# A change to a kernel

A Trainium2 kernel in raw Bass. Each change is traced through the code before it is run; then its result is given, and at the end why.

## The inputs

From the reference program:

~~~python
D_MODEL = 1024
BATCH = 1
SEQ = 256
DEPTH = 2
D_FF = 4 * D_MODEL
NORM_EPS = 1e-6
N_EVEN = (DEPTH + 1) // 2
N_ODD = DEPTH // 2
GDN_HEADS = 8
GDN_HEAD_DIM = 64
GDN_WIDTH = GDN_HEADS * GDN_HEAD_DIM
GDN_CONV = 4
GDN_CHUNK = 64
SC_WIDTH = D_MODEL - GDN_WIDTH
SC_CONV = 3
EVEN_IN = 4 * GDN_WIDTH + 2 * GDN_HEADS + 3 * SC_WIDTH
NSA_HEADS = 16
NSA_HEAD_DIM = D_MODEL // NSA_HEADS
NSA_KV_GROUPS = 4
NSA_HPG = NSA_HEADS // NSA_KV_GROUPS
NSA_KV_WIDTH = NSA_KV_GROUPS * NSA_HEAD_DIM
CMP_BLOCK = 32
CMP_STRIDE = 16
CMP_HIDDEN = 256
SEL_BLOCK = 64
N_SELECT = 16
WINDOW = 512
Q_BLOCK = 128
ODD_IN = NSA_HEADS * NSA_HEAD_DIM + 6 * NSA_KV_WIDTH + 3 * NSA_HEADS
ROPE_THETA = 500000.0
ROPE_DIM = NSA_HEAD_DIM // 4
N_A = DEPTH // 2
N_B = DEPTH - N_A
D_FF_2 = ((8 * D_MODEL // 3 + 127) // 128) * 128
FFN_RES_SCALE = 0.5
D_A = 2 * D_MODEL
CHUNK = 128
SGU_GROUPS = 8
SGU_GROUP_DIM = D_A // SGU_GROUPS
SB_HEADS = 16
SB_HEAD_DIM = D_MODEL // SB_HEADS
SB_KV_HEADS = 4
def setup_inputs(seed=0):
    out = dict(first_inputs(seed))
    for name, value in second_inputs(seed + 1).items():
        if name != "x":
            out[name + "_2"] = value
    return out
def setup_inputs(seed=0):
    import zlib
    import numpy as np
    out = dict(_drawn_inputs(seed))
    spreads = {}
    factors = {'mix_norm': 3.625,
     'mlp_norm': 12.65,
     'final_norm': 4.569,
     'ev_o_norm': 41.98,
     'od_cmp_pos': 17.961,
     'ffn_norm_2': 3.967,
     'mix_norm_2': 4.007,
     'a_ln_g_2': 35.484,
     'a_ln_b_2': 34.894,
     'a_b_s_2': 4.92,
     'kv_norm_2': 21.305,
     'final_norm_2': 8.404}
    for name, (base, spread) in spreads.items():
        noise = np.random.default_rng([zlib.crc32(name.encode()), seed]).standard_normal(out[name].shape)
        drawn = base * np.exp(spread * noise) if base else spread * noise
        out[name] = jnp.asarray(drawn.astype(out[name].dtype))
    for name, factor in factors.items():
        out[name] = (out[name] * factor).astype(out[name].dtype)
    return out
~~~

## The kernel

This version passes the check below. Parts that the changes do not touch are left out, as marked.

~~~python
from contextlib import ExitStack
import concourse.bass as bass
from concourse import mybir
F32 = mybir.dt.float32
F32R = mybir.dt.float32r
ACT = mybir.ActivationFunctionType
ALU = mybir.AluOpType
AXX = mybir.AxisListType.X
P = 128
T = 256
TT = T // P
D = 1024
DK = D // P
NB = 512
PK = 4
PANEL = PK * NB
# ... lines 17 to 19 left out
EPS = 1e-6
# ... lines 21 to 43 left out
        self.panel, self.block = panel, block
def lay_out_products(layers):
    owner = {"ev": "mix0", "od": "mix1"}
    out, panel, block = {}, 0, 0
# ... lines 48 to 78 left out
    for level in range(1, 7):
        half = 1 << (level - 1)
# ... lines 81 to 103 left out
def build(nc, dram, layers=LAYERS):
    prod, panels = lay_out_products(layers)
# ... lines 106 to 138 left out
    with ExitStack() as ctx:
# ... lines 140 to 156 left out
        w_hi = sb("w_hi", [P, 2, PANEL], F32R)
        w_lo = sb("w_lo", [P, 2, PANEL], F32R)
        x_sb = sb("x_sb", [P, TT, D])
        h_both = sb("h_both", [P, 2, DK, T], F32R)
        h_hi, h_lo = h_both[:, 0, :, :], h_both[:, 1, :, :]
# ... lines 162 to 206 left out
        gd_kz = view("gd_kz", [P, TT, NB], 74 * KB)
# ... lines 208 to 210 left out
        gd_sq = view("gd_sq", [P, TT, NB], 88 * KB)
# ... lines 212 to 215 left out
        gd_o = view("gd_o", [P, TT, NB], 8 * KB)
# ... lines 217 to 227 left out
        gd_qss = view("gd_qss", [P, 2, TT, 8], par_at + 1920)
        gd_gc = view("gd_gc", [P, T], 88 * KB)
        gd_ro = view("gd_ro", [P, TT, 3, 8], par_at + 2048)
# ... lines 231 to 271 left out
        ps = ctx.enter_context(nc.psum_tensor("ps", [P, 8, NB], F32))
        acc = [[ps[:, 2 * b + t, :] for t in range(TT)] for b in range(2)]
# ... lines 274 to 280 left out
        hi_ready = sem("hi_ready")
        lo_ready = sem("lo_ready")
        w_used = sem("w_used")
# ... lines 284 to 334 left out
        gd_ybl = sem("gd_ybl")
# ... lines 336 to 346 left out
        gd_kvs = sem("gd_kvs")
# ... lines 348 to 365 left out
        gd_wts = sem("gd_wts")
# ... lines 367 to 374 left out
        gd_of = sem("gd_of")
        gd_oq = sem("gd_oq")
        gd_or = sem("gd_or")
        gd_on = sem("gd_on")
        gd_zn = sem("gd_zn")
# ... lines 380 to 441 left out
        if "mix0" in layers:
            read["ev_in"], read["ev_out"] = (gd_in, 0, TT), (x_ready, at["mix0"][1], TT)
# ... lines 444 to 451 left out
        block = ctx.enter_context(nc.Block())
        mixers = [a for a in layers if a in ("mix0", "mix1", "sb")]
# ... lines 454 to 460 left out
        def y_banks(layer, tt=0):
            before = sum(TT * (1 if a == "mix0" else 2) for a in mixers[:mixers.index(layer)])
            return before + tt * (1 if layer == "mix0" else 2)
# ... lines 464 to 469 left out
                return 4 + par
            return 7 if par and u in (0, 1, 5, 7, 8, 9) else 6
        def parts_until(u):
            return sum(ns_parts[:u + 1])
# ... lines 474 to 480 stand in the diff
        def _(sp):
            def load(slot, panel, wait_lo):
                if wait_lo is not None:
                    sp.wait_ge(lo_ready, wait_lo)
# ... lines 485 to 493 left out
            for q in range(2, min(RING, panels)):
# ... lines 495 to 497 left out
            turns = (panels - RING) // RING
# ... lines 499 to 502 left out
            for q in range(RING + RING * max(turns, 0), panels):
                load(q % RING, q, 2 * (q - RING) + 2)
            for half in range(2):
                cols = slice(half * NB, (half + 1) * NB)
# ... lines 507 to 512 left out
        def _(pe):
            def multiply(q, b, bs, i, j, a_hi, a_lo, k_at=0, halves=(0, 1)):
                panel = q.panel + q.per * b + j
                slot = (q.panel + q.per * bs + j) % 2
                nk = min(PK, q.kt - PK * j)
# ... lines 518 to 520 left out
                for s in halves:
# ... lines 522 to 528 left out
                    pe.wait_ge(hi_ready, 2 * panel + s + 1)
                    for kk in range(s * half, (s + 1) * half):
                        k = PK * j + kk
                        hi = w_hi[:, slot, kk * NB:(kk + 1) * NB]
# ... lines 533 to 536 left out
                    pe.wait_ge(lo_ready, 2 * panel + s + 1)
                    for kk in range(s * half, (s + 1) * half):
                        k = PK * j + kk
                        lo = w_lo[:, slot, kk * NB:(kk + 1) * NB]
# ... lines 541 to 544 left out
                if 1 in halves:
                    done.then_inc(w_used, 1)
            def multiply_turned(q, b, bs, halves=(0, 1)):
# ... lines 548 to 550 left out
                for s in halves:
# ... lines 552 to 558 left out
                    pe.wait_ge(hi_ready, 2 * panel + s + 1)
# ... lines 560 to 563 left out
                for s in halves:
                    pe.wait_ge(lo_ready, 2 * panel + s + 1)
# ... lines 566 to 569 left out
                if 1 in halves:
                    done.then_inc(w_used, 1)
            def multiply_by_tile(q, b, first_j, a_hi, a_lo):
                bank = acc[(q.block + b) % 2]
                for tt in range(TT):
                    rows = slice(tt * P, (tt + 1) * P)
                    for j in range(first_j, q.per):
# ... lines 577 to 579 left out
                        for s in range(2):
                            if tt == 0:
                                pe.wait_ge(hi_ready, 2 * panel + s + 1)
                            for kk in range(s * half, (s + 1) * half):
                                hi = w_hi[:, panel % 2, kk * NB:(kk + 1) * NB]
                                pe.matmul(bank[tt], a_hi[:, PK * j + kk, rows], hi, start=False, stop=False)
                                pe.matmul(bank[tt], a_lo[:, PK * j + kk, rows], hi, start=False, stop=False)
                            if tt == 0:
                                pe.wait_ge(lo_ready, 2 * panel + s + 1)
                            for kk in range(s * half, (s + 1) * half):
                                lo = w_lo[:, panel % 2, kk * NB:(kk + 1) * NB]
                                done = pe.matmul(bank[tt], a_hi[:, PK * j + kk, rows], lo, start=False,
                                                 stop=(PK * j + kk == q.kt - 1))
                        if tt == 1:
                            done.then_inc(w_used, 1)
# ... lines 595 to 647 left out
            def hidden_layer(layer, f_count):
# ... lines 649 to 665 left out
                for b in range(down.blocks):
                    for j in range(down.per):
                        if b == 0:
                            pe.wait_ge(t_lo, t0 + min(PK * (j + 1), down.kt) // f_count)
# ... lines 670 to 688 left out
            def out_product(layer, q):
                for b in range(q.blocks):
                    for j in range(q.per):
                        if b == 1 and j == 1 and early_norm(layer):
                            norm_batch(early_norm(layer), 0)
                        if b == 0:
                            pe.wait_ge(y_lo, y_banks(layer, TT) - (1 if j == 0 and layer != "mix0" else 0))
                        multiply(q, b, b, 0, j, h_hi, h_lo)
            def transpose_y(layer, tt, src, tiles=8, bank=4):
                n = y_before(layer) + tt
                pe.wait_ge(y_tm, n + 1)
                for f in range(tiles):
                    done = pe.transpose(ps[:, bank + f // 4, f % 4 * P:(f % 4 + 1) * P],
                                        src[:, f * P:(f + 1) * P], ident)
                done.then_inc(y_tps, 1)
            def spatial_gating():
                q, out = prod["sgu_in"], prod["sgu_out"]
                t0 = at["sgu"][0] + 2
                def mix(pair):
                    if pair == 2:
                        pe.wait_ge(sgu_in, TT * q.blocks)
                    elif pair:
                        pe.wait_ge(sgu_s, TT * pair)
# ... lines 712 to 741 left out
            def out_part(layer, out, i, s, parts=(0, 1)):
# ... lines 743 to 745 left out
                pe.wait_ge(hi_ready, 2 * panel + s + 1)
                for kk in parts:
                    k = 2 * i + kk
                    hi = w_hi[:, panel % 2, (2 * s + kk) * NB:(2 * s + kk + 1) * NB]
# ... lines 750 to 754 left out
                pe.wait_ge(lo_ready, 2 * panel + s + 1)
                for kk in parts:
                    k = 2 * i + kk
                    lo = w_lo[:, panel % 2, (2 * s + kk) * NB:(2 * s + kk + 1) * NB]
# ... lines 759 to 762 left out
                if 1 in parts:
                    if s == 1:
                        done.then_inc(w_used, 1)
# ... lines 766 to 869 left out
            def delta_rule():
                q, out = prod["ev_in"], prod["ev_out"]
                tiles = ((0, 0), (1, 1), (0, 1), (1, 0))
                def half(c):
                    return slice(64 * c, 64 * c + 64)
                def block_t(n):
                    pe.wait_ge(gd_in, TT * (n + 1))
                    if n == 0:
                        pe.wait_ge(t_lo, at["mix0"][0] + 2)
# ... lines 879 to 952 left out
                def value_solutions(tt):
# ... lines 954 to 957 left out
                    for u in range(8):
                        par, pair = u // 4, u % 4
                        h, at_col = 2 * pair + par, (4 * tt + pair) * 64
                        for c in range(2):
                            done = pe.matmul(ps[half(c), 6 + par, at_col:at_col + 64], gd_xt[half(c), tt, u, :],
                                             gd_v[half(c), tt, h * 64:(h + 1) * 64], start=(tt == 0 and pair == 0), stop=True,
                                             skip_group_check=True)
                    done.then_inc(gd_up, 1)
                def key_solutions(tt):
                    pe.wait_ge(gd_iv, TT * 5)
                    for pair in range(4):
                        at_col = (4 * tt + pair) * 64
                        for c, par in tiles:
                            h = 2 * pair + par
                            done = pe.matmul(ps[half(par), 4 + c, at_col:at_col + 64], gd_kg[half(c), tt, h * 64:(h + 1) * 64],
                                             gd_xt[half(c), tt, 4 * par + pair, :], start=(tt == 0 and pair == 0), stop=True,
                                             skip_group_check=True)
                    done.then_inc(gd_wp, 1)
                def from_state(n):
                    tt, c = n // 2, n % 2
                    if n:
                        pe.wait_ge(gd_st, n)
                        pe.wait_ge(gd_wts, tt + 1)
                        for pair in range(4):
                            for par in range(2):
                                at_col = (4 * tt + pair) * 64
                                done = pe.matmul(ps[half(c), 6 + par, at_col:at_col + 64], gd_wt[half(par), tt, c, pair, :],
                                                 gd_s[half(par), pair, :], start=False, stop=True, skip_group_check=True)
# ... lines 986 to 990 left out
                    for pair in range(4):
                        for par in range(2):
                            at_col = (4 * tt + pair) * 64
                            toks = slice(tt * P + 64 * c, tt * P + 64 * c + 64)
                            done = pe.matmul(ps[half(c), 2 + par, at_col:at_col + 64], gd_c[half(par), 4 + pair, toks],
                                             gd_s[half(par), pair, :], start=(tt == 0 and pair == 0), stop=True, skip_group_check=True)
                    done.then_inc(gd_qs, 1)
                def from_values(n):
                    tt, c = n // 2, n % 2
                    pe.wait_ge(gd_vs, n + 1)
                    if n < 3:
# ... lines 1002 to 1008 stand in the diff
                    for u in range(8):
                        h = 2 * (u % 4) + u // 4
# ... lines 1011 to 1016 stand in the diff
                    for s in halves:
                        pe.wait_ge(hi_ready, 2 * panel + s + 1)
                        for kk in (2 * s, 2 * s + 1):
                            k = PK * j + kk
                            hi = w_hi[:, panel % 2, kk * NB:(kk + 1) * NB]
                            for tt in range(TT):
                                rows = slice(tt * P, (tt + 1) * P)
                                bank = acc[(out.block + b) % 2][tt]
                                pe.matmul(bank, h_hi[:, k, rows], hi, start=(k == 0), stop=False)
                                pe.matmul(bank, h_lo[:, k, rows], hi, start=False, stop=False)
                        pe.wait_ge(lo_ready, 2 * panel + s + 1)
                        for kk in (2 * s, 2 * s + 1):
                            k = PK * j + kk
                            lo = w_lo[:, panel % 2, kk * NB:(kk + 1) * NB]
                            for tt in range(TT):
                                rows = slice(tt * P, (tt + 1) * P)
                                bank = acc[(out.block + b) % 2][tt]
                                done = pe.matmul(bank, h_hi[:, k, rows], lo, start=False, stop=(k == DK - 1))
                    if 1 in halves:
                        done.then_inc(w_used, 1)
                enter("mix0", q)
# ... lines 1038 to 1078 left out
                for level in range(2, 7):
                    for tt in range(TT):
                        level_p(level, tt)
                    for tt in range(TT):
                        level_x(level, tt)
                value_solutions(0)
                value_solutions(1)
                key_solutions(0)
# ... lines 1087 to 1104 stand in the diff
                if early_norm("mix0"):
                    norm_batch(early_norm("mix0"), 0)
                out_panel(3, (1,))
            def sparse_attention():
                q, out = prod["od_in"], prod["od_out"]
                spare = acc[(q.block + 3) % 2], acc[(q.block + 4) % 2]
# ... lines 1111 to 1349 left out
        def _(act):
            act.preload_act_table_set("silu_and_others")
            def split(q, b, bs, i, j, halves=(0, 1)):
                static = q.panel + q.per * bs + j
                panel = q.panel + q.per * b + j
                half = min(PK, q.kt - PK * j) // 2 * NB
                if static == 0 and halves == (0,):
                    act.wait_ge(raw_first, 16)
                elif 0 in halves or static == 0:
                    act.wait_ge(raw_full[static % RING], 16 * (static // RING + 1) + 16 * i)
                    if static >= 2:
                        act.wait_ge(w_used, panel - 1)
                for s in halves:
                    part = slice(s * half, (s + 1) * half)
                    act.activation(w_hi[:, static % 2, part], raw[:, static % RING, part],
                                   ACT.Copy).then_inc(hi_ready, 1)
# ... lines 1366 to 1442 left out
            def hidden_layer(layer, f_count):
# ... lines 1444 to 1450 left out
                def low_part(b, bs):
                    bank = 2 * ((up.block + bs) % 2)
                    act.wait_ge(w_used, up.panel + b + 1)
# ... lines 1454 to 1532 left out
            def copy_block(q, dst, done_sem, func=ACT.Copy):
                def evacuate(b):
                    act.wait_ge(w_used, q.panel + q.per * (b + 1))
# ... lines 1536 to 1545 left out
            def next_norm(layer, panels_used):
                if early_norm(layer):
                    act.wait_ge(w_used, panels_used)
# ... lines 1549 to 1556 left out
            def spatial_gating():
# ... lines 1558 to 1560 left out
                def evacuate(b):
                    act.wait_ge(w_used, q.panel + q.per * (b + 1))
# ... lines 1563 to 1593 left out
            def split_part(out, i, s):
                panel = out.panel + i
                act.wait_ge(raw_full[panel % RING], 16 * (panel // RING + 1))
                act.wait_ge(w_used, panel - 1)
                part = slice(2 * s * NB, 2 * (s + 1) * NB)
                act.activation(w_hi[:, panel % 2, part], raw[:, panel % RING, part], ACT.Copy).then_inc(hi_ready, 1)
# ... lines 1600 to 1603 left out
            def stick_breaking():
# ... lines 1605 to 1634 left out
                def weights(u):
# ... lines 1636 to 1676 left out
            def delta_rule():
                q, out = prod["ev_in"], prod["ev_out"]
                def evacuate(b):
                    act.wait_ge(w_used, q.panel + q.per * (b + 1))
                    if 0 < b < 6:
                        act.wait_ge(gd_tp, b)
                    for tt in range(TT):
                        dst, func = (tm[:, tt, :], ACT.Copy) if b < 6 else (gd_z[:, tt, :], ACT.Silu)
                        act.activation(dst, acc[(q.block + b) % 2][tt], func, scale=rstd[:, tt:tt + 1]).then_inc(gd_in, 1)
# ... lines 1686 to 1709 left out
                def squares(src, tt):
                    act.activation(gd_sq[:, tt, :], src, ACT.Square).then_inc(gd_tks, 1)
# ... lines 1712 to 1759 left out
                split(q, 6, 6, 0, 1)
                store(5)
                for n in range(10):
                    act.wait_ge(gd_pp, n + 1)
# ... lines 1764 to 1778 stand in the diff
                split(out, 1, 1, 0, 0)
                store_y("mix0", 0, tiles=4, bank=6, k_at=4)
                store_y("mix0", 1, tiles=4, bank=7, k_at=4)
                split(out, 1, 1, 0, 1)
                next_norm("mix0", out.panel + 3)
            def sparse_attention():
                q, out = prod["od_in"], prod["od_out"]
                spare = 2 * ((q.block + 3) % 2), 2 * ((q.block + 4) % 2)
                def evacuate(b):
                    act.wait_ge(w_used, q.panel + q.per * (b + 1))
                    for tt in range(TT):
                        src = acc[(q.block + b) % 2][tt]
# ... lines 1791 to 1943 left out
        def _(dve):
            def split(q, b, bs, i, j, halves=(0, 1)):
                static = q.panel + q.per * bs + j
                panel = q.panel + q.per * b + j
                half = min(PK, q.kt - PK * j) // 2 * NB
                for s in halves:
                    part = slice(s * half, (s + 1) * half)
                    dve.wait_ge(hi_ready, 2 * panel + s + 1)
                    dve.tensor_tensor(w_lo[:, static % 2, part], raw[:, static % RING, part],
                                      w_hi[:, static % 2, part].bitcast(F32), ALU.subtract).then_inc(lo_ready, 1)
# ... lines 1954 to 1968 left out
            def residual():
# ... lines 1970 to 1977 left out
                elif q.name == "ev_out" and b == 0:
                    dve.wait_ge(w_used, q.panel + 3)
                else:
                    dve.wait_ge(w_used, q.panel + q.per * (b + 1))
# ... lines 1982 to 1984 left out
                for tt in range(TT):
                    cols = x_sb[:, tt, b * NB:(b + 1) * NB]
                    factor = scale if isinstance(scale, float) else scale[:, tt:tt + 1]
                    dve.scalar_tensor_tensor(cols, bank[tt], factor, cols, ALU.mult, ALU.add).then_inc(x_ready, 1)
# ... lines 1989 to 2009 left out
            def hidden_layer(layer, f_count):
# ... lines 2011 to 2016 left out
                def summed(b, bs):
# ... lines 2018 to 2024 left out
                    dve.tensor_tensor(by_tile(tm[:, 1, :]), two[bank][:, :, 0:T], by_tile(tm[:, 0, :]), ALU.add).then_inc(hid_sum, 1)
# ... lines 2026 to 2109 left out
            def final_norm():
# ... lines 2111 to 2115 left out
                for tt in range(TT):
                    if tt == 0:
                        dve.wait_ge(out_first, 3)
                    else:
                        dve.wait_ge(w_used, q.panel + q.per * (b + 1))
                    dve.scalar_tensor_tensor(x_sb[:, tt, cols], bank[tt], scale[:, tt:tt + 1], x_sb[:, tt, cols],
                                             ALU.mult, ALU.add).then_inc(x_ready, 1)
# ... lines 2123 to 2125 left out
                    dve.scalar_tensor_tensor(ms[:, tt:tt + 1], ss_half[:, 1, tt:tt + 1], 1.0 / D, ms[:, tt:tt + 1],
                                             ALU.mult, ALU.add).then_inc(ms_ready, 1)
# ... lines 2128 to 2161 left out
            def spatial_gating():
# ... lines 2163 to 2165 left out
                for b in range(1, q.blocks):
# ... lines 2167 to 2169 left out
                    if b == 4:
                        dve.wait_ge(sgu_in, TT * 4)
                        dve.tensor_reduce(v_stat[:, 1, :], v_sums[:, :, :], AXX, ALU.add).then_inc(sgu_mean, 1)
# ... lines 2173 to 2175 left out
                    if b == 6:
                        dve.wait_ge(sgu_rs, 3)
                        dve.wait_ge(sgu_params, 64)
                        for tt in range(TT):
# ... lines 2180 to 2185 left out
                            dve.tensor_tensor(v, v, ln_rows[:, 1, :], ALU.add).then_inc(sgu_v, 1)
                            if tt == 0:
                                split(q, 7, 7, 0, 0)
                def gate(pair):
                    dve.wait_ge(sgu_in, TT * (5 + pair))
                    for tt in range(TT):
                        dve.wait_ge(sgu_mix, TT * pair + tt + 1)
# ... lines 2193 to 2215 left out
            def split_part(out, i, s):
                panel = out.panel + i
                part = slice(2 * s * NB, 2 * (s + 1) * NB)
                dve.wait_ge(hi_ready, 2 * panel + s + 1)
                dve.tensor_tensor(w_lo[:, panel % 2, part], raw[:, panel % RING, part],
                                  w_hi[:, panel % 2, part].bitcast(F32), ALU.subtract).then_inc(lo_ready, 1)
# ... lines 2222 to 2235 left out
            def stick_breaking():
                q, out = prod["sb_q"], prod["sb_out"]
                def minus_absolute(u):
# ... lines 2239 to 2248 left out
                    dve.scalar_tensor_tensor(soft, soft, -2.0, z, ALU.mult, ALU.add).then_inc(sb_mag, 1)
                def softplus(u):
                    soft = sb_soft[:, u % 6, :]
                    dve.wait_ge(sb_ln, u + 1)
                    dve.scalar_tensor_tensor(soft, ps[:, 4 + u % 3, :], 0.0, soft, ALU.max, ALU.add).then_inc(sb_sp, 1)
# ... lines 2254 to 2274 left out
            def step(ins):
                taken[0] += 1
                ins.then_inc(dve_step, 1)
                dve.wait_ge(dve_step, taken[0])
            def each_head(ap):
                return ap.rearrange("p (h d) -> p h d", d=64)
# ... lines 2281 to 2284 left out
            def delta_rule():
# ... lines 2286 to 2300 left out
                def gates():
                    dve.wait_ge(gates_ps, 2)
                    dve.wait_ge(rstd_ready, at["mix0"][2] + 1)
# ... lines 2304 to 2322 left out
                def decays():
                    dve.wait_ge(gd_gx, 1)
                    for par in range(2):
                        rows = slice(64 * par, 64 * par + 64)
                        done = dve.tensor_copy(gd_dec[rows, :, :, :].rearrange("p c t h -> p (c t) h"),
                                               gd_exp[rows, 2:4, :, :].rearrange("p c t (h r) -> p r (c t) h", r=2)[:, par])
                    step(done)
                def key_factor():
                    for tt in range(TT):
                        dve.wait_ge(gd_tks, 2 * tt + 1)
                        done = dve.tensor_reduce(gd_kss[:, 0, tt, :], each_head(gd_sq[:, tt, :]), AXX, ALU.add)
                    done.then_inc(gd_ssr, 1)
                    dve.wait_ge(gd_ssr, 1)
                    step(dve.tensor_scalar(gd_kss[:, 1, :, :], gd_kss[:, 0, :, :], 1.0, EPS, ALU.mult, ALU.add))
                    step(dve.reciprocal(gd_kss[:, 0, :, :], gd_kss[:, 1, :, :]))
# ... lines 2338 to 2340 left out
                def level1(tt):
                    mask = cst("level1").unsqueeze(1).broadcast_to([P, 8, 64])
                    eye = cst("eye64").unsqueeze(1).broadcast_to([P, 8, 64])
                    step(dve.tensor_tensor(gd_xt[:, tt], gd_zt[:, tt], mask, ALU.mult))
                    step(dve.tensor_tensor(gd_xt[:, tt], eye, gd_xt[:, tt], ALU.subtract))
# ... lines 2346 to 2353 left out
                def from_old_state(n):
                    tt, c = n // 2, n % 2
                    rows = slice(64 * c, 64 * c + 64)
                    o = gd_o[rows, tt, :].rearrange("p (q r d) -> p r q d", r=2, d=64)
                    dve.wait_ge(gd_qs, n + 1)
                    dve.tensor_tensor(o, ps[rows, 2:4, tt * 256:(tt + 1) * 256].rearrange("p r (q d) -> p r q d", d=64),
                                      by_unit(gd_exp[rows, 0, tt, :]), ALU.mult).then_inc(gd_os, 1)
                def output(tt):
                    dve.wait_ge(gd_os, 2 * tt + 2)
                    dve.wait_ge(gd_av, 2 * tt + 2)
# ... lines 2364 to 2375 stand in the diff
                split(q, 1, 1, 0, 1)
                dve.wait_ge(gates_split, 1)
                dve.tensor_tensor(gd_wab_both[:, :, 1, :], gd_wab[:, :].rearrange("p (k n) -> p k n", n=16),
                                  gd_wab_both[:, :, 0, :].bitcast(F32), ALU.subtract).then_inc(gates_split, 1)
# ... lines 2380 to 2405 left out
                for tt in range(TT):
                    dve.wait_ge(gd_tks, tt + 5)
                    done = dve.tensor_reduce(gd_qss[:, 0, tt, :], each_head(gd_sq[:, tt, :]), AXX, ALU.add)
# ... lines 2409 to 2419 left out
                for tap in range(3):
                    for f in range(4):
# ... lines 2422 to 2424 left out
                        else:
                            done = dve.scalar_tensor_tensor(dst, src, w, dst, ALU.mult, ALU.add)
                    step(done)
                x = [gd_xx[:, tt].rearrange("p u i -> p (u i)") for tt in range(TT)]
                xt = [gd_xt[:, tt].rearrange("p u i -> p (u i)") for tt in range(TT)]
                for level in range(2, 7):
                    for tt in range(TT):
                        if level < 6:
                            dve.wait_ge(gd_dx, TT * (level - 2) + tt + 1)
# ... lines 2434 to 2436 left out
                            dve.tensor_tensor(xt[tt], xt[tt], ps[:, 3 + 2 * tt, :], ALU.subtract).then_inc(gd_iv, 1)
                    for tt in range(TT if level < 6 else 0):
                        dve.wait_ge(gd_xi, TT * (level - 2) + tt + 1)
                        dve.transpose(xt[tt], x[tt]).then_inc(gd_iv, 1)
# ... lines 2441 to 2446 stand in the diff
                for n in range(4):
                    tt, c = n // 2, n % 2
                    rows = slice(64 * c, 64 * c + 64)
                    if n:
# ... lines 2451 to 2456 left out
                        dve.wait_ge(gd_up, TT)
                    src = ps[rows, 6:8, tt * 256:(tt + 1) * 256].rearrange("p r (q d) -> p r q d", d=64)
                    dve.tensor_tensor(units(gd_vt[rows, tt]), src, by_unit(gd_kss[rows, 2, tt, :]), ALU.mult).then_inc(gd_vs, 1)
                    if n:
# ... lines 2461 to 2467 stand in the diff
                        else:
                            dve.tensor_copy(gd_s[:, :, :], new).then_inc(gd_st, 1)
# ... lines 2470 to 2483 stand in the diff
                store_y("mix0", 0, tiles=4, bank=6, k_at=4)
                store_y("mix0", 1, tiles=4, bank=7, k_at=4)
                split(out, 1, 1, 0, 1)
                pending.append((out, 0, 1.0))
                residual()
                if early_norm("mix0"):
                    norm_store(early_norm("mix0"), 0)
                pending.append((out, 1, 1.0))
            def sparse_attention():
                q, out = prod["od_in"], prod["od_out"]
                def compression_input(kv):
# ... lines 2495 to 2499 left out
                    for half in range(2):
                        for par in range(2):
                            rows = slice(64 * par, 64 * par + 64)
# ... lines 2503 to 2506 left out
                            dve.tensor_tensor(dst, taps, pos, ALU.add).then_inc(ns_x, 1)
                def store_compressed():
                    step(dve.memset(ns_kct[:, :, :, :].rearrange("p g r n -> p (g r n)"), 0.0))
                    dve.wait_ge(ns_kvp, 1)
                    for par in range(2):
                        rows = slice(64 * par, 64 * par + 64)
# ... lines 2513 to 2519 left out
                def rotate_queries(half):
# ... lines 2521 to 2531 left out
                    dve.tensor_tensor(x2, rot[:, 2], rot[:, 3], ALU.add).then_inc(ns_rope, 1)
                def spread(ap):
                    return ap.unsqueeze(2).broadcast_to([P, 16, 16])
                def compressed_maxima(half):
                    c = ns_c[:, half, :, :].rearrange("p t (s n) -> p (t s) n", n=16)
                    dve.wait_ge(ns_cs, half + 1)
                    for tt in range(TT):
                        add = cst("cmp_add")[:, 16 * tt:16 * tt + 16]
# ... lines 2540 to 2677 left out
        def _(pool):
            pool.wait_ge(params_loaded, 16)
            pool.wait_ge(x2_loaded, 16)
            def inverse_rms(layer):
                r0 = at[layer][2]
                pool.wait_ge(ss_ready, sums_before(layer) + (2 * TT if layer == "fin1" else 3 * TT if after_final(layer) else TT))
                if layer == "fin2":
                    pool.tensor_scalar(ms[:, :], ss_half[:, 0, :], 1.0 / D, EPS, ALU.mult, ALU.add).then_inc(ms_ready, 1)
# ... lines 2686 to 2695 left out
                if layer == "fin1":
                    pool.tensor_scalar(ms[:, :], ss_half[:, 0, :], 1.0 / D, EPS, ALU.mult, ALU.add).then_inc(ms_ready, 1)
# ... lines 2698 to 2704 left out
                pool.tensor_scalar(ms[:, :], sums[:, :], 1.0 / D, EPS, ALU.mult, ALU.add).then_inc(ms_ready, 1)
# ... lines 2706 to 2722 left out
            def spatial_gating():
# ... lines 2724 to 2732 left out
                pool.tensor_tensor(v_stat[:, 2, :], v_sq[:, :, 0], v_sq[:, :, 1], ALU.add).then_inc(sgu_rs, 1)
                pool.wait_ge(sgu_rs, 1)
                pool.tensor_scalar(v_stat[:, 1, :], v_stat[:, 2, :], 1.0 / (2 * D), LN_EPS, ALU.mult,
                                   ALU.add).then_inc(sgu_rs, 1)
# ... lines 2737 to 2739 left out
            def step(ins):
                taken[0] += 1
                ins.then_inc(pool_step, 1)
                pool.wait_ge(pool_step, taken[0])
            def delta_rule():
# ... lines 2745 to 2771 left out
                step(pool.tensor_tensor(gd_kss[:, 3, :, :], gd_kss[:, 1, :, :], half, ALU.pow))
                pool.tensor_tensor(gd_kss[:, 3, :, :], gd_kss[:, 3, :, :], gd_kss[:, 1, :, :], ALU.mult).then_inc(gd_nk, 1)
                def masks(level):
                    for tt in range(TT):
                        if level >= 4:
                            pool.wait_ge(gd_pp, TT * (level - 4) + tt + 1)
                        pool.tensor_tensor(gd_ml[:, level % 2, tt], gd_zt[:, tt],
                                           cst(f"level{level}").unsqueeze(1).broadcast_to([P, 8, 64]), ALU.mult).then_inc(gd_mlr, 1)
# ... lines 2780 to 2791 left out
                                       ALU.mult).then_inc(gd_kvs, 1)
                for level in range(4, 7):
                    masks(level)
                for tt in range(TT):
# ... lines 2796 to 2810 stand in the diff
                    pool.wait_ge(x_ready, at["mix1"][1])
                for dst, name in ((ns_pos[:, :, :], "ns_pos"), (ns_wg[:, :], "ns_wg"), (ns_w2k[:, :, :], "ns_w2k"),
                                  (ns_w2v[:, :, :], "ns_w2v")):
                    pool.dma_start(dst, dram[name]).then_inc(ns_params, 16)
                pool.dma_start(ns_w1[:, :, :, :], dram["ns_w1"]).then_inc(ns_w1_in, 16)
# ... lines 2816 to 2825 left out
                pool.tensor_tensor(x2, ns_krot[:, 2], ns_krot[:, 3], ALU.add).then_inc(ns_kr, 1)
# ... lines 2827 to 2838 left out
            for layer in layers:
                if layer == "mix0":
# ... lines 2841 to 2854 left out
def lay_out(a, layers=LAYERS):
    import numpy as np
    def panels(w):
        w = np.asarray(w)
        k, n = w.shape
        kt, blocks = k // P, n // NB
        per = -(-kt // PK)
        out = np.zeros((blocks, per * PK, P, NB), np.float32)
        out[:, :kt] = w.reshape(kt, P, blocks, NB).transpose(2, 0, 1, 3)
        return out.reshape(blocks, per, PK, P, NB).transpose(0, 1, 3, 2, 4).reshape(blocks * per, P, PANEL)
# ... lines 2865 to 2877 left out
    ev_out = np.asarray(a["ev_w_out"])[0]
# ... lines 2879 to 2882 left out
    weights = {
        "ev_in": ev_main, "ev_out": np.concatenate([ev_out[512:], ev_out[:512]]),
# ... lines 2885 to 2888 left out
        "kv": a["w_kv_2"], "sb_q": a["b_w_q_2"][0], "sb_out": a["b_w_o_2"][0],
    }
    for i in range(2):
        for j in range(2):
# ... lines 2893 to 2899 stand in the diff
        "ffn00": a["ffn_norm_2"][0][0], "ffn01": a["ffn_norm_2"][0][1], "ffn10": a["ffn_norm_2"][1][0],
        "ffn11": a["ffn_norm_2"][1][1], "sgu": a["mix_norm_2"][0], "sb": a["mix_norm_2"][1], "kv": a["kv_norm_2"],
        "fin1": a["final_norm"],
    }
# ... lines 2904 to 2906 left out
    const[:, CONST_AT["norm0"][0]:CONST_AT["norm0"][1]] = norm_t[:, NORMS.index("mix0")]
# ... lines 2908 to 2935 left out
~~~

## The check

Each version is built for the chip and then run in the instruction-level simulator with its race detector on. The run must end, and the outputs must be finite and agree with the reference within bounds. A version can fail by a data race, a semaphore race, a deadlock, NaN or inf, wrong values, a read of memory that it has not written, or a refusal by the build. The simulator fills memory that was never written with NaN and refuses most reads of bytes that still belong to an earlier tile.

## Change 1, to the kernel above

~~~diff
--- before.py
+++ after.py
@@ -474,7 +474,7 @@
         def steps(first, blocks):
             turns = (blocks - first) // RING
             return turns, first + RING * turns
-        EV_ORDER = ((0, 0), (1, 0), (0, 1), (1, 1))
+        EV_ORDER = ((1, 0), (0, 0), (0, 1), (1, 1))
         def out_block(i, s):
             return s if i == 3 else 1 - s
         @block.sync
@@ -1002,7 +1002,7 @@
                         pe.wait_ge(gd_kvs, tt + 5)
                         for u in range(8):
                             pair, par = u // 2, u % 2
-                            done = pe.matmul(ps[half(par), 1, pair * 64:(pair + 1) * 64], gd_kz[half(c), tt, u * 64:(u + 1) * 64],
+                            done = pe.matmul(ps[half(par), 4 if n else 1, pair * 64:(pair + 1) * 64], gd_kz[half(c), tt, u * 64:(u + 1) * 64],
                                              gd_vt[half(c), tt, 4 * par + pair, :], start=(pair == 0), stop=True,
                                              skip_group_check=True)
                         done.then_inc(gd_dp, 1)
@@ -1011,6 +1011,19 @@
                         done = pe.matmul(ps[half(c), 5 if tt else 0, h * 64:(h + 1) * 64], gd_at[half(c), tt, u, :], gd_vt[half(c), tt, u, :],
                                          start=(u == 0), stop=True, skip_group_check=True)
                     done.then_inc(gd_av, 1)
+                def panel_rows(n, tt, kk):
+                    b, j = EV_ORDER[n]
+                    panel = out.panel + n
+                    k = PK * j + kk
+                    bank = acc[(out.block + b) % 2][tt]
+                    rows = slice(tt * P, (tt + 1) * P)
+                    hi = w_hi[:, panel % 2, kk * NB:(kk + 1) * NB]
+                    lo = w_lo[:, panel % 2, kk * NB:(kk + 1) * NB]
+                    pe.wait_ge(hi_ready, 2 * panel + kk // 2 + 1)
+                    pe.matmul(bank, h_hi[:, k, rows], hi, start=(k == 0), stop=False)
+                    pe.matmul(bank, h_lo[:, k, rows], hi, start=False, stop=False)
+                    pe.wait_ge(lo_ready, 2 * panel + kk // 2 + 1)
+                    return pe.matmul(bank, h_hi[:, k, rows], lo, start=False, stop=False)
                 def out_panel(n, halves=(0, 1)):
                     b, j = EV_ORDER[n]
                     panel = out.panel + n
@@ -1087,18 +1100,27 @@
                 key_solutions(1)
                 pe.wait_ge(gd_in, TT * 7)
                 from_state(0)
+                pe.wait_ge(gd_ybl, 1)
                 for n in range(4):
+                    if n:
+                        panel_rows(0, 1, n - 1)
                     from_values(n)
                     if n < 3:
                         from_state(n + 1)
-                pe.wait_ge(gd_ybl, 1)
+                panel_rows(0, 1, 3)
                 pe.wait_ge(gd_os, 4)
-                out_panel(0)
+                out_panel(1, (0,))
+                pe.wait_ge(gd_of, 1)
+                for kk in range(PK):
+                    done = panel_rows(0, 0, kk)
+                done.then_inc(w_used, 1)
                 transpose_y("mix0", 0, gd_o[:, 0, :], tiles=4, bank=6)
-                pe.wait_ge(gd_of, TT)
-                out_panel(1, (0,))
-                transpose_y("mix0", 1, gd_o[:, 1, :], tiles=4, bank=7)
-                out_panel(1, (1,))
+                for kk in (2, 3):
+                    for tt in range(TT):
+                        done = panel_rows(1, tt, kk)
+                    if kk == 2:
+                        transpose_y("mix0", 1, gd_o[:, 1, :], tiles=4, bank=7)
+                done.then_inc(w_used, 1)
                 pe.wait_ge(y_lo, y_banks("mix0", TT))
                 out_panel(2)
                 out_panel(3, (0,))
@@ -1764,15 +1786,18 @@
                     act.activation(gd_p[:, n % 2].rearrange("p u i -> p (u i)"), ps[:, 6 + n % 2, :], ACT.Copy).then_inc(gd_ps, 1)
                     if n == 1:
                         evacuate(6)
+                        split(out, 0, 0, 0, 0, (0,))
+                    if n == 3:
+                        split(out, 0, 0, 0, 0, (1,))
                     if n == 5:
                         act.wait_ge(gd_yb, 1)
                         act.activation(h_hi[:, 0:4, :], gd_sc[:, :, :], ACT.Copy).then_inc(gd_ybh, 1)
+                split(out, 0, 0, 0, 1, (0,))
                 act.wait_ge(gd_wp, TT)
                 for tt in range(TT):
                     act.activation(gd_wt[:, tt].rearrange("p c q i -> p c (q i)"), ps[:, 4:6, tt * 256:(tt + 1) * 256], ACT.Copy,
                                    scale=-1.0).then_inc(gd_wts, 1)
-                split(out, 0, 0, 0, 0)
-                split(out, 0, 0, 0, 1)
+                split(out, 0, 0, 0, 1, (1,))
                 for tt in range(TT):
                     act.wait_ge(gd_of, tt + 1)
                     act.activation(gd_sq[:, tt, :], gd_o[:, tt, :], ACT.Square).then_inc(gd_oq, 1)
@@ -2364,12 +2389,15 @@
                     dve.tensor_tensor(gd_o[:, tt, :], gd_o[:, tt, :], ps[:, 5 if tt else 0, :], ALU.add).then_inc(gd_of, 1)
                 def output_squares(tt):
                     dve.wait_ge(gd_oq, tt + 1)
-                    dve.tensor_reduce(gd_ro[:, tt, 0, :], each_head(gd_sq[:, tt, :]), AXX, ALU.add).then_inc(gd_or, 1)
+                    step(dve.tensor_reduce(gd_ro[:, tt, 0, :], each_head(gd_sq[:, tt, :]), AXX, ALU.add))
+                    dve.wait_ge(gd_zn, 1)
+                    dve.scalar_tensor_tensor(gd_ro[:, tt, 2, :], gd_ro[:, tt, 0, :], 1.0 / 64, gd_qss[:, 1, tt, :],
+                                             ALU.mult, ALU.add).then_inc(gd_or, 1)
                 def output_norm(tt):
                     dve.wait_ge(gd_on, tt + 1)
                     step(dve.tensor_tensor(each_head(gd_o[:, tt, :]), each_head(gd_o[:, tt, :]), of_heads(gd_ro[:, tt, 0, :]), ALU.mult))
                 def gate_output(tt):
-                    dve.wait_ge(gd_zn, 2)
+                    dve.wait_ge(gd_zn, 3)
                     dve.tensor_tensor(gd_o[:, tt, :], gd_o[:, tt, :], gd_z[:, tt, :], ALU.mult).then_inc(y_tm, 1)
                 enter("mix0", q)
                 split(q, 1, 1, 0, 0)
@@ -2441,6 +2469,10 @@
                     if level == 2:
                         dve.wait_ge(gd_ts, 6)
                         dve.tensor_tensor(gd_sc[:, :, :], gd_sc[:, :, :], gd_b[:, :, :], ALU.mult).then_inc(gd_yb, 1)
+                    if level in (3, 4):
+                        split(out, 0, 0, 0, 0, halves=(level - 3,))
+                    if level == 6:
+                        split(out, 0, 0, 0, 1, halves=(0,))
                     if level == 5:
                         dve.wait_ge(gd_ybh, 1)
                         dve.tensor_tensor(h_lo[:, 0:4, :], gd_sc[:, :, :], h_hi[:, 0:4, :].bitcast(F32), ALU.subtract).then_inc(gd_ybl, 1)
@@ -2461,7 +2493,7 @@
                         from_old_state(n - 1)
                     if n < 3:
                         dve.wait_ge(gd_dp, n + 1)
-                        new = ps[:, 1, 0:256].rearrange("p (q d) -> p q d", d=64)
+                        new = ps[:, 4 if n else 1, 0:256].rearrange("p (q d) -> p q d", d=64)
                         if n:
                             dve.wait_ge(gd_sdr, n)
                             dve.tensor_tensor(gd_s[:, :, :], gd_sd[:, :, :], new, ALU.add).then_inc(gd_st, 1)
@@ -2470,14 +2502,12 @@
                     if n == 2:
                         output(0)
                 from_old_state(3)
+                output(1)
                 output_squares(0)
-                split(out, 0, 0, 0, 0, halves=(0,))
-                output(1)
-                split(out, 0, 0, 0, 0, halves=(1,))
+                split(out, 0, 0, 0, 1, halves=(1,))
                 output_squares(1)
                 output_norm(0)
                 gate_output(0)
-                split(out, 0, 0, 0, 1)
                 output_norm(1)
                 gate_output(1)
                 split(out, 1, 1, 0, 0)
@@ -2796,15 +2826,14 @@
                     pool.tensor_tensor(heads(gd_kz[:, tt, :]), heads(gd_k[:, tt, :]), of_heads(gd_exp[:, 1, tt, :]),
                                        ALU.mult).then_inc(gd_kvs, 1)
                 pool.wait_ge(gd_ssr, 2)
-                step(pool.tensor_scalar(gd_qss[:, 1, :, :], gd_qss[:, 0, :, :], 64 * EPS, 64 * EPS * EPS, ALU.mult, ALU.add))
+                pool.tensor_scalar(gd_qss[:, 1, :, :], gd_qss[:, 0, :, :], 64 * EPS, 64 * EPS * EPS, ALU.mult,
+                                   ALU.add).then_inc(gd_zn, 1)
                 pool.wait_ge(gd_in, TT * 7)
                 for tt in range(TT):
                     z = heads(gd_z[:, tt, :])
                     pool.tensor_tensor(z, z, gd_onorm[:, :].unsqueeze(1).broadcast_to([P, 8, 64]), ALU.mult).then_inc(gd_zn, 1)
                 for tt in range(TT):
                     pool.wait_ge(gd_or, 1 + tt)
-                    step(pool.tensor_scalar(gd_ro[:, tt, 1, :], gd_ro[:, tt, 0, :], 1.0 / 64, 0.0, ALU.mult, ALU.add))
-                    step(pool.tensor_tensor(gd_ro[:, tt, 2, :], gd_ro[:, tt, 1, :], gd_qss[:, 1, tt, :], ALU.add))
                     pool.tensor_tensor(gd_ro[:, tt, 0, :], gd_ro[:, tt, 2, :], cst("neg_half")[:, 0:8], ALU.pow).then_inc(gd_on, 1)
             def sparse_attention():
                 if at["mix1"][1]:
@@ -2893,7 +2922,7 @@
             weights[f"ffn{i}{j}_up"] = a["ffn_w_in_2"][i][j]
             weights[f"ffn{i}{j}_down"] = a["ffn_w_out_2"][i][j]
     stream = np.concatenate([panels_by_rows(weights[n]) if n in ("od_out", "sb_out") else
-                             panels(weights[n])[[0, 2, 1, 3]] if n == "ev_out" else
+                             panels(weights[n])[[2, 0, 1, 3]] if n == "ev_out" else
                              turned_panels(weights[n], n.startswith("ffn")) if n.endswith("_up") else panels(weights[n]) for n in prod])
     norms = {
         "mix0": a["mix_norm"][0], "mlp0": a["mlp_norm"][0], "mix1": a["mix_norm"][1], "mlp1": a["mlp_norm"][1],
~~~

### Trace

1. Hunks in order.
- H1: `EV_ORDER` swaps its first two entries, so panel 0 is block 1 (j=0) and panel 1 is block 0 (j=0).
- H2: the `gd_dp` matmuls write PSUM bank `4 if n else 1`.
- H3: new `panel_rows(n, tt, kk)` with three matmuls into `acc[(out.block+b)%2][tt]`, waiting on `hi_ready` and `lo_ready`.
- H4: PE order; `panel_rows(0,1,·)` enters the chunk loop; `gd_ybl`, `gd_os`, `gd_of` and `w_used` are touched.
- H5: ACT splits of panels 0 and 1 move earlier, half by half (`w_hi`, `hi_ready`, `w_used`).
- H6: DVE `output_squares` computes `gd_ro[:,tt,2]` and waits `gd_zn` 1; `gate_output` waits 3.
- H7: DVE splits move into levels 3, 4, 6 (`w_lo`, `lo_ready`).
- H8: DVE reads bank `4 if n else 1`.
- H9: DVE tail reordered.
- H10: Pool increments `gd_zn` for `gd_qss` and loses two steps.
- H11: host panel order `[2, 0, 1, 3]`.

2. Data order. `panels` indexes `block*per + j` with per=2, so index 2 is (1,0), 0 is (0,0), 1 is (0,1), 3 is (1,1). This matches `EV_ORDER`. `split(out,0,0,0,j)` addresses stream panel `out.panel + j`, as `panel_rows` does. Block 0 ends at n=2 in both versions, so `dve.wait_ge(w_used, q.panel + 3)` still fits.

3. Which banks do the blocks take? `out.block` is set in left-out lines. In the passing code `out_panel(0)` (block 0) runs before `gd_of` is waited on, while `output(0)` reads bank 0. With block 0 in banks 0,1 the order would come from a chain such as `gd_os` 4, since DVE issues `output(0)` at n=2 before `from_old_state(3)`. `ev_in` has seven evacuated blocks (`TT * 7`), and `evacuate(6)` runs while banks 6,7 hold levels. If `ev_in` starts at block 0, `out.block` is 7: block 0 gets `acc[1]` (banks 2,3) and block 1 gets `acc[0]` (banks 0,1). The waits fit this. Block 0 starts after `gd_os` 4, when the reads of `ps[rows, 2:4]` end, and block 1 started after `gd_of`, when bank 0 is read. So `panel_rows(0,1,·)` writes bank 1, `panel_rows(0,0,·)` bank 0, and panel 1 banks 2,3.

4. Bank 1. The loop at n=0 has no `panel_rows`; `from_values(0)` writes bank 1, and DVE copies it with `.then_inc(gd_st, 1)`. `from_state(1)` runs `pe.wait_ge(gd_st, n)` with n=1. Only then does `panel_rows(0,1,0)` write bank 1, with `start=(k == 0)`. Could it overwrite the unread state? The `gd_st` 1 wait closes that. The Trainium skill, "PSUM — Partial Sum Buffer", says a starting matmul clears the written bits of its bank on the quadrants it writes. No other group uses bank 1 afterwards, since n=1,2 go to bank 4. kk=1,2,3 accumulate, and `out_panel(3)` continues at k=4..7.

5. Bank 4, earlier reader. `key_solutions` writes banks `4 + c`, and ACT reads `ps[:, 4:6, tt*256:(tt+1)*256]` for tt=0, then tt=1, incrementing `gd_wts` to 1, then 2. `from_values(1)` writes `ps[half(par), 4, pair*64:(pair+1)*64]`, columns 0..255, on all partitions. Before it PE has passed `from_state(1)`: tt=0, so `pe.wait_ge(gd_wts, tt + 1)` is a wait for 1 only. That covers the tt=0 read of columns 0..255. The tt=1 read takes columns 256..511 of the same bank 4 on all 128 partitions. Is it ordered before the write at n=1?

6. Chains into `from_values(1)`:
- `gd_vs` 2 comes from DVE at n=1, which waits on PE's `from_state(1)`; those lines are left out.
- `gd_kvs` 5 comes from Pool's `gd_kz`.
- `gd_ybl` 1 follows ACT's n=5 copy, which is before the `gd_wt` copies.
- `panel_rows(0,1,0)` waits `hi_ready` `2*panel+1`, given by ACT at n=1 of its loop, also earlier.
- `gd_wts` 2 is first waited in `from_state(2)`, after `from_values(1)`.
- `hi_ready` `2*(panel+1)+2`, the first ACT increment after the tt=1 copy, is waited only at `panel_rows(1,·,2)`.
- Lines 986 to 990 and 2451 to 2456 are left out.

No printed line puts the tt=1 copy before the write. The passing code needed no such order. Its first write to banks 4/5 in this loop was bank 5 at n=2 (`5 if tt else 0`), after `gd_wts` 2. The same skill page states that two engines on one bank and quadrant collide even at disjoint columns. PE's write at n=1 and ACT's tt=1 read form an unordered pair in bank 4. DVE's read of `ps[:, 4, 0:256]` at n=1 is likewise unordered against that ACT read. The bytes are disjoint, and in time the copy ends well before, so values stay right.

7. Bank 4 at n=2. `from_state(2)` waits `gd_st` 2, incremented by the DVE add that reads bank 4 at n=1, so the second write is ordered. `start=(pair == 0)` clears the bits per half, and later pairs overwrite their columns.

8. Banks 0, 2, 3. `out_panel(1,(0,))` follows `gd_os` 4 and starts both tiles at k=0; `panel_rows(1,tt,2..3)` accumulate. `panel_rows(0,0,·)` follows `gd_of` 1, the increment of `output(0)`, the reader of bank 0. The transposes wait `y_tm`, which comes after DVE's last read of banks 6,7 by way of `gd_of`, `gd_oq` and `gd_on`. The dropped `gd_of` TT guarded bank 5's reader, which no new write touches here.

9. `w_used`. Panel 0's increment sits on the last tt=0 matmul, after all tt=1 rows; panel 1's comes next. The Trainium skill, "TensorE: Matmul & The Clock Gate", says matmuls finish in program order, so the counts `out.panel+1` and `+2` mean panels 0 and 1 are done. Panel 1's first half runs before panel 0's increment, but uses the other slot.

10. Splits and deadlock. ACT's half 0 of panel 0 waits `w_used` `panel-1`, already implied by `evacuate(6)`, which waits `out.panel`. Half 1 skips waits, following half 0 on the same engine. Panel 1 half 0 waits `w_used` `out.panel`, already met. `hi_ready` rises +1,+2,+3,+4 in order. DVE at level 3 needs ACT past n=1, at level 4 past n=3, and at level 6 past n=9. With TT copies per level from level 2, those are levels 2, 3 and 6, none depending on later DVE work. `lo_ready` keeps the same order. The last DVE half waits on ACT's split, which precedes ACT's `gd_of` waits. `raw_full` for these panels needs only `lo_ready` of older panels. No cycle appears.

11. `gd_zn`. Increments are now `gd_qss` (1) and two `gd_z` (2, 3), all on Pool in order, with `gd_in` waited between. `gate_output` waits the full 3. The wait for 1 is met first by the `gd_qss` write. Pool's step after that write is gone, but Pool no longer reads it. The new DVE op computes `ro0/64 + qss1`, equal to the two removed steps. `step` orders the reduce before it, `gd_or` orders it before Pool's `pow`, and `gd_on` orders the result before `output_norm`. All operands are SBUF fp32 from partition 0, which is legal.

12. Weighing. Data order, counts, arithmetic and banks 0 to 3 close on printed lines, with bank 1 the closest call, closed by `gd_st` 1. One place stays open: bank 4 is written at n=1 with only `gd_wts` 1 behind it, while ACT's tt=1 read of that bank is unordered. The columns are disjoint and some waits are left out, so the fault is not certain to be reported. The forecast is a PSUM bank conflict on bank 4, reported as a data race.

Verdict before the run: it fails with a data race (chance of passing: 45 in 100).

### Result

The version failed with a data race.

~~~text
PsumBankConflict: PSUM bank conflict (core 0): PE WRITE(ps) and the earlier Activation READ(ps) both use PSUM bank 4, partitions 0-31, and nothing orders them: the earlier instruction is Activation instruction #105 and engine PE is only synchronized with Activation instructions through #104.
Prior Instruction I-8152 : ACT Activation out=[dt.float32@gd_wt_86_set+512:[[1024, 128], [1, 512]]] in=[dt.float32@ps_set+2304:[[4096, 128], [512, 2], [1, 256]], 0, -1, 0] func=ActivationFunctionType.Copy  update:S[gd_wts]++1
Current Instruction I-1307 :  PE Matmult wait:S[gd_kvs]>=5 out=[dt.float32@ps_set+2048:[[4096, 64], [1, 64]]] in=[dt.float32@gd_vt_87_set+65536:[[1024, 64], [1, 64]], dt.float32@gd_kz_79_set+65536:[[1024, 64], [1, 64]]] start_tensor_calc=True stop_tensor_calc=True tile_size=(64, 64) tile_position=(64, 0) 
~~~

## Trying a fix

Steps 5 and 6 found this fault. `ps_set+2304` is bank 4 plus 256 columns, ACT's tt=1 copy (#105); #104 is the tt=0 copy, all that `gd_wts` 1 covers. The PE write at 2048 is `from_values(1)`. A repair must make PE wait for `gd_wts` 2 before it.

~~~diff
--- before.py
+++ after.py
@@ -978,5 +978,5 @@
                     if n:
                         pe.wait_ge(gd_st, n)
-                        pe.wait_ge(gd_wts, tt + 1)
+                        pe.wait_ge(gd_wts, TT)
                         for pair in range(4):
                             for par in range(2):
~~~

`from_state(1)` now waits for both ACT copies before `from_values(1)` writes bank 4, and DVE's read inherits that order through `gd_dp`. The copies need only `gd_wp` TT, which PE has already signalled, and an earlier half split whose `w_used` count is met, so no cycle appears. Later writes to banks 4 and 5 inherit the order too. The remaining risk is a second fault in left-out lines, such as another `gd_zn` wait or a buffer overlap. Chance of passing: 84 in 100.

The patched version passed the check.

The pass confirms that PE's wait for `gd_wts` 2 orders the pair; the patched version was not run on a chip. It cures the fault, but also orders the `from_state(1)` matmuls after the tt=1 copy, though they need only value 1. The cause's "must" is too strong: a later ACT increment of `hi_ready` would serve. The forecast's "need only" is false: the half split waits on `raw_full`, and ACT's n == 5 turn on `gd_yb`.

## Why change 1 failed

The rule comes from the Trainium skill, "PSUM — Partial Sum Buffer": two engines must be ordered per bank and 32-partition quadrant, even at disjoint columns. Before the change the state matmuls wrote bank 1, and the loop's first write to the banks ACT reads was bank 5 at n=2, behind `gd_wts` 2. On a chip an overlap raises `PSUM_COLLISION` and can corrupt the read; whether the two overlap in time is not run.

The trace in hindsight. Steps 5 and 6 decided it.

Step 6 has one false claim: `hi_ready` `2*(panel+1)+2` "is waited only at `panel_rows(1,·,2)`". DVE's `split(out, 0, 0, 0, 1, halves=(1,))` waits for that value too, as does kk=3; all come after n=1, so the finding stands. Its "so values stay right" rests on a timing guess, not run; the skill page that it cites also says that colliding readers mostly get wrong data.

Step 8 names a wrong link for tile 0: `gd_of` 1 comes from `output(0)` at n == 2, before DVE's n=3 read of banks 6,7. `pe.wait_ge(gd_vs, n + 1)` in `from_values(3)` orders that read before the transposes, so the conclusion holds.

The failing run settles step 12's doubt: no left-out wait orders the pair, and disjoint columns are reported. Step 3 (`out.block` 7) and step 10's level mapping rested on left-out lines. The patched version's pass shows no second fault behind the first.

To carry over. When a matmul output moves to another PSUM bank, list every access to that bank by another engine, read or write, in the 32-partition quadrants that the matmul writes, whatever its columns. Check that a chain of waits orders each of them against the matmul, not only the one on the same columns.
